# A change to a kernel

A Trainium2 kernel in raw Bass. Each change is traced through the code before it is run; then its result is given, and at the end why.

## The inputs

From the reference program:

~~~python
D_MODEL = 1024
BATCH = 1
SEQ = 256
DEPTH = 1
CHUNK = 64
N_META = 16
N_HEADS = 8
HEAD_DIM = 64
V_HEAD_DIM = 2 * HEAD_DIM
ATT_QK = N_HEADS * 2 * HEAD_DIM
ATT_V = N_HEADS * V_HEAD_DIM
CONV_CH = D_MODEL
CONV_K = 31
D_FF = 2816
FFN_CONV_K = 3
QB = 128
NEG_INF = -1e30
IN_COLS = 2 * ATT_QK + ATT_V + 2 * CONV_CH + 2 * D_MODEL
N_MEM = 256
EPS = 1e-6
NEG = -1e30
A_HEADS = 16
A_HEAD_DIM = 64
A_WIDTH = A_HEADS * A_HEAD_DIM
MOBA_BLOCK = 256
MOBA_TOPK = 3
MOBA_Q_CHUNK = 32
ROPE_THETA = 10000.0
B_HEADS = 8
B_KEY_DIM = 128
B_VAL_DIM = D_MODEL // B_HEADS
B_KEY_WIDTH = B_HEADS * B_KEY_DIM
B_VAL_WIDTH = B_HEADS * B_VAL_DIM
HGRN_CHUNK = 64
X_HEADS = 4
X_HEAD_DIM = D_MODEL // X_HEADS
FFN_HIDDEN = ((8 * D_MODEL + 3 * 256 - 1) // (3 * 256)) * 256
IN_WIDTHS = (A_WIDTH, A_WIDTH, A_WIDTH, B_KEY_WIDTH, B_KEY_WIDTH, B_VAL_WIDTH, B_VAL_WIDTH, D_MODEL, D_MODEL)
IN_WIDTH = A_WIDTH * 3 + B_KEY_WIDTH * 2 + B_VAL_WIDTH * 2 + D_MODEL * 2
def setup_inputs(seed=0):
    out = dict(first_inputs(seed))
    for name, value in second_inputs(seed + 1).items():
        if name != "x":
            out[name + "_2"] = value
    return out
def setup_inputs(seed=0):
    import zlib
    import numpy as np
    out = dict(_drawn_inputs(seed))
    spreads = {}
    factors = {'lambda_k1': 3.355,
     'lambda_q2': 3.542,
     'conv_dw_b': 3.691,
     'conv_ln_b': 6.857,
     'ffn_dw_b': 3.499,
     'norm_mix_g_2': 5.071,
     'hgrn_lb_logits_2': 3.103,
     'hgrn_norm_g_2': 8.0,
     'norm_x_g_2': 8.0,
     'norm_mem_g_2': 8.0,
     'norm_ffn_g_2': 16.42,
     'final_norm_g_2': 7.768}
    for name, (base, spread) in spreads.items():
        noise = np.random.default_rng([zlib.crc32(name.encode()), seed]).standard_normal(out[name].shape)
        drawn = base * np.exp(spread * noise) if base else spread * noise
        out[name] = __import__('jax').numpy.asarray(drawn.astype(out[name].dtype))
    for name, factor in factors.items():
        out[name] = (out[name] * factor).astype(out[name].dtype)
    return out
~~~

## The kernel

This version passes the check below. Parts that the changes do not touch are left out, as marked.

~~~python
from contextlib import ExitStack
import concourse.bass as bass
from concourse import mybir
F32 = mybir.dt.float32
F32R = mybir.dt.float32r
I32 = mybir.dt.int32
ALU = mybir.AluOpType
ACT = mybir.ActivationFunctionType
AX = mybir.AxisListType.X
P = 128
D = 1024
KB = D // P
SEQ = 256
META = 16
T1 = META + SEQ
LEAD = 2
Q0 = META - LEAD
TQ = T1 - Q0
# ... lines 19 to 21 left out
TAPS = 31
# ... lines 23 to 35 left out
TABLE = [
    ("norm_mix_w", KB), ("subln_w", 1), ("conv_dw_w", KB * TAPS), ("conv_dw_b", KB), ("conv_ln_w", KB),
# ... lines 38 to 43 left out
AT = {}
TABLE_W = 0
for _name, _w in TABLE:
    AT[_name] = TABLE_W
    TABLE_W += _w
PHASES = [
    ("heads1", 4, (0, 1, 2, 3, 0, 1, 2, 3), (2,) * 8),
    ("mem_v", 1, (0, 1, 2, 3), (2,) * 4),
# ... lines 52 to 58 left out
    ("heads2", 4, (0, 1, 2, 0, 1, 2, 1, 2), (2,) * 8),
    ("branch_a", 1, (0, 1, 2, 3), (2,) * 4),
    ("branch_b", 1, (0, 1, 2, 3), (2,) * 4),
    ("mix_out2", 1, (0, 1, 2, 3), (2,) * 4),
    ("cross_q", 1, (0, 1, 2, 3), (2,) * 4),
    ("cross_out", 1, (0, 1, 2, 3), (2,) * 4),
    ("up2", 5, (0, 1, 2, 3), (2,) * 4),
    ("up2_end", 1, (0, 1), (2,) * 2),
    ("down2", 2, (2, 3, 0, 1), (1,) * 4),
    ("down2_end", 1, (2, 3, 0), (1, 1, 4)),
]
SPLIT = ("heads1", "mem_v", "up1", "up1_end", "down1", "down1_end", "forget", "heads2", "mix_out2", "cross_q", "up2", "up2_end", "down2", "down2_end")
HIGH, LOW = 4, 6
# ... lines 72 to 78 stand in the diff
        chunk, done, landed, used = 0, 0, [0] * RING, [0] * 4
# ... lines 80 to 86 stand in the diff
            self.split_at[name] = split
            split += iters * len(slots) * (name in SPLIT) + SPARE * (name == "heads2")
            chunk += iters * len(slots)
            done += iters * sum(tiles)
            for s in slots:
                landed[s] += iters
            for b in banks:
                used[b] += iters
        self.chunks = chunk
    def landed(self, phase, i, c):
        _, _, landed, _, _, slots, _, _ = self.at[phase]
# ... lines 98 to 104 left out
    def done(self, phase, i, t):
        _, done, _, _, _, _, tiles, _ = self.at[phase]
        return i * sum(tiles) + (done + t + 1)
    def bank(self, phase, t):
        return self.at[phase][7][t]
    def before(self, phase, i, t):
        _, _, _, used, _, _, _, banks = self.at[phase]
        b = banks[t]
        return i * banks.count(b) + (1 + used[b] + banks[:t].count(b))
STREAM = Stream()
CREDITED = ("tile_read", "bank_full", "bank_read", "probs_ready", "level_ready", "decay_ready", "conv_ready", "act_ready")
INPUTS = {"mix1": 0, "mem": 1, "ffn1": 2, "mix2": 3, "mixed2": 4, "cross": 5, "ffn2": 6}
def credit(name):
    return 1 if name.startswith(CREDITED) else 0
BODY = {}
BODY[('tensor', 'heads1')] = {'kv_ready': 1, 'bank_read4': 4, 'probs_ready': 4, 'bank_read6': 4, 'bank_read7': 4}
BODY[('tensor', 'heads2')] = {'bank_read7': 4, 'khs_ready': 2, 'level_ready': 16, 'bank_read2': 2, 'bank_read3': 4, 'bank_read4': 4, 'probs_ready': 4, 'bank_read5': 4, 'bank_read6': 2}
# ... lines 122 to 128 stand in the diff
BODY[('vector', 'up2')] = {}
BODY[('gpsimd', 'up1')] = {'act_ready0': 2, 'hidden_high': 4, 'act_ready1': 2}
BODY[('gpsimd', 'heads2')] = {'decay_ready': 16}
BODY[('gpsimd', 'up2')] = {'hidden_high': 4}
class Tally:
    def __init__(self, engine):
        self.engine, self.base, self.inside, self.i, self.body = engine, {}, {}, None, {}
    def before(self, sem, k=1):
        v = self.now(sem)
        (self.base if self.i is None else self.inside)[sem.name] = \
            (self.base if self.i is None else self.inside).get(sem.name, 0 if self.i is not None else credit(sem.name)) + k
        return v
# ... lines 141 to 148 stand in the diff
    def enter(self, loop, i):
        self.i, self.loop, self.inside = i, loop, {}
        self.body = BODY.get((self.engine, loop), {})
    def leave(self, iters):
        check_body(self.engine, self.loop, self.inside, self.body)
        for name, k in self.inside.items():
            self.base[name] = self.base.get(name, credit(name)) + iters * k
        self.i = None
def check_body(engine, loop, found, stated):
    assert found == stated, (engine, loop, found)
def hold(eng, sem, value):
    if not (isinstance(value, int) and value <= 0):
        eng.wait_ge(sem, value)
def blocks_kernel(nc, a):
    ctx = ExitStack()
    with ctx:
# ... lines 165 to 170 left out
        def sem(name):
            return ctx.enter_context(nc.semaphore(name))
        ring = sb("ring", [P, RING, KB * CW])
        table = sb("table_sb", [P, TABLE_W])
        res = sb("res", [P, KB, T1])
        res2 = sb("res2", [P, KB, SEQ])
        xT = sb("xT", [P, KB, T1])
        sq = sb("sq", [P, KB, T1])
        k_mem = sb("k_mem", [P, KB, SEQ])
        v_mem = sb("v_mem", [P, 2, D])
        glu = sb("glu", [P, KB, TAPS - 1 + T1])
        conv = sb("conv", [P, KB, TQ])
        branch = sb("branch", [P, 3 * KB, TQ])
        gates, att = branch[:, 0:2 * KB, :], branch[:, 2 * KB:3 * KB, :]
        act = sb("act", [P, FT, SEQ])
        work = sb("work", [P, 4864])
        root = sb("root", [P, T1])
        rinv = sb("rinv", [P, T1])
        small = sb("small", [P, 96])
        parts = rounded("parts", [P, RING - HIGH, KB * CW], "ring", HIGH * KB * CW)
        x_high = rounded("x_high", [P, KB, T1], "xT")
        x_low = rounded("x_low", [P, KB, TQ], "glu")
        act_high = rounded("act_high", [P, FT, SEQ], "act")
        act_low = rounded("act_low", [P, FT, TQ], "branch")
        x_low1 = rounded("x_low1", [P, KB, T1], "act", KB * SEQ)
# ... lines 196 to 198 left out
        ps = ctx.enter_context(nc.psum_tensor("ps", [P, 8, 512], F32))
        def carve(region, at, *shape):
            n = 1
            for d in shape:
                n *= d
            flat = region[:, at:at + n]
            if len(shape) == 1:
                return flat
            if len(shape) == 2:
                return flat.rearrange("p (a b) -> p a b", b=shape[1])
            return flat.rearrange("p (a b c) -> p a b c", b=shape[1], c=shape[2])
        def col(name, j=0, n=1):
            return table[:, AT[name] + j:AT[name] + j + n] if isinstance(j, int) else \
                table[:, bass.ds(j + AT[name], n)]
        ones, ident = col("ones", 0, P), col("ident", 0, P)
        qT = carve(work, 0, 2, TQ)
        kT = carve(work, 516, 2, T1)
# ... lines 216 to 226 stand in the diff
        aM = carve(work, 256, HEADS, META)
        aMT = carve(work, 384, HEADS, LEAD)
        taps = carve(work, 0, 8, SEQ)
        silu_g = carve(work, 2048, 4, SEQ)
        actf = act[:, :, :].rearrange("p a b -> p (a b)")
        mem = carve(actf, 0, KB, SEQ)
        att_root = carve(actf, 2048, 2, 4 * TQ)
        vM = carve(actf, 4608, D)
        bT = conv_f = conv[:, :, :].rearrange("p a b -> p (a b)")
        bT = carve(conv_f, 0, HEADS, SEQ)
        gluf = glu[:, :, :].rearrange("p a b -> p (a b)")
        kh = carve(gluf, 0, HEADS, SEQ)
        attf = branch[:, :, :].rearrange("p a b -> p (a b)")[:, 2 * KB * TQ:3 * KB * TQ]
# ... lines 240 to 244 left out
        q_r = carve(work, 0, 2, SEQ)
        k_r = carve(work, 512, 2, SEQ)
        rope_t = carve(work, 1024, 2, SEQ)
        vA = carve(work, 1536, 2, CW)
        iN = carve(work, 2048, 2, CW)
        p2 = carve(work, 2560, 3 * P)
        p2T = carve(work, 2944, 3 * P)
        tanh_q = carve(work, 3328, 2, SEQ)
        qh = carve(work, 3840, 2, SEQ)
# ... lines 254 to 262 left out
        cos = carve(work, 4352, SEQ)
        sin = carve(work, 4608, SEQ)
        tanh_o = carve(actf, 4992, 2, SEQ)
        branch_t = carve(work, 0, 2, SEQ)
        head_root = carve(work, 512, 2, 4 * SEQ)
        rope_a, rope_b, rope_c = (carve(work, 3072 + SEQ * j, SEQ) for j in range(3))
# ... lines 269 to 271 left out
        pX = carve(work, 0, 2, SEQ)
        pXT = carve(work, 512, 2, SEQ)
        nmax, rsum, rden, coef = (small[:, 2 * j:2 * j + 2] for j in range(4))
        neg_lam, lam_t, sub_w = small[:, 8:9], small[:, 10:14], small[:, 14:15]
        m_max, m_sum = small[0:LEAD, 16:32], small[0:LEAD, 32:48]
        lb, one_lb, lb_t = small[:, 48:56], small[:, 56:64], small[:, 64:88]
        hgrn_g = small[:, 88:96]
        table_in, res_in, mem_in, pos_in, out_sent = (sem(n) for n in ("table_in", "res_in", "mem_in", "pos_in", "out_sent"))
        landed = [sem(f"chunk_landed{s}") for s in range(RING)]
        tile_done = sem("tile_done")
        tile_read = [sem(f"tile_read{b}") for b in range(4)]
        bank_full = {b: sem(f"bank_full{b}") for b in range(2, 8)}
        bank_read = {b: sem(f"bank_read{b}") for b in range(2, 8)}
        dve_step, act_step, pool_step = sem("dve_step"), sem("act_step"), sem("pool_step")
        consts_ready = sem("consts_ready")
        squared, rooted, normed = sem("squared"), sem("rooted"), sem("normed")
        max_ready, probs_ready = sem("max_ready"), sem("probs_ready")
        kv_ready = sem("kv_ready")
        conv_ready = sem("conv_ready")
        meta_shift, meta_exp, meta_probs, meta_T, meta_done = (sem(n) for n in ("meta_shift", "meta_exp", "meta_probs", "meta_T", "meta_done"))
        att_gated = sem("att_gated")
        centered, conv_root, conv_scaled, conv_act = (sem(n) for n in ("centered", "conv_root", "conv_scaled", "conv_act"))
        mixed = sem("mixed")
        tap0, gate_act = sem("tap0"), sem("gate_act")
        act_ready = [sem("act_ready0"), sem("act_ready1")]
        forget_ready, log_ready, cum_ready, lb_exp = sem("forget_ready"), sem("log_ready"), sem("cum_ready"), sem("lb_exp")
        angle_ready, rope_ready = sem("angle_ready"), sem("rope_ready")
        diff_ready, decay_ready, level_ready, khs_ready = (sem(n) for n in ("diff_ready", "decay_ready", "level_ready", "khs_ready"))
        hgrn_ready, tanh_ready = sem("hgrn_ready"), sem("tanh_ready")
        split_high, split_low = sem("split_high"), [sem("split_low0"), sem("split_low1")]
        x_high_ready, x_low_ready, hidden_high, hidden_low = (sem(n) for n in ("x_high_ready", "x_low_ready", "hidden_high", "hidden_low"))
        place_waited, diff_waited = sem("place_waited"), sem("diff_waited")
        def spread(x, width):
            return x.rearrange("p (j o) -> p j o", o=1).to_broadcast([x.shape[0], x.shape[1], width])
# ... lines 306 to 317 left out
        def _(sp):
            for k in range(0, KB, 2):
                sp.dma_start(res[:, k:k + 2, :], a["h_in"][:, k:k + 2, :]).then_inc(res_in, 16)
            for s in [*tile_read, *bank_full.values(), *bank_read.values(), probs_ready, level_ready, decay_ready, conv_ready, *act_ready]:
                sp.sem_inc(s, 1)
            last = [[] for _ in range(RING)]
            def load(phase, i, c, free):
                first, _, _, _, _, slots, _, _ = STREAM.at[phase]
                for sem_, value in free:
                    sp.wait_ge(sem_, value)
                sp.dma_start(ring[:, slots[c], :], a["weights"][i * len(slots) + (first + c)]).then_inc(landed[slots[c]], 16)
            def used(phase, i, c):
                if phase in SPLIT:
                    return [(split_low[0], STREAM.split(phase, i, c)), (split_low[1], STREAM.split(phase, i, c))]
                return [(tile_done, STREAM.done(phase, i, sum(STREAM.at[phase][6][:c + 1]) - 1))]
            for phase, iters, slots, tiles in PHASES:
# ... lines 334 to 342 left out
                for c in range(len(slots)):
                    last[slots[c]] = used(phase, iters - 1, c)
                    if phase == "branch_a" and c < SPARE:
                        last[slots[c]] += used("heads2", 3, 8 + c)
                    if phase in SPLIT:
                        done = STREAM.done(phase, iters - 1, sum(tiles[:c + 1]) - 1)
                        last[HIGH + STREAM.parity(phase, c)] = last[LOW + STREAM.parity(phase, c)] = [(tile_done, done)]
                if phase == "heads2":
                    last[X_SLOT] = [(tile_done, done)]
                    for slot in range(HIGH, RING):
                        last[slot] = last[slot] + used("heads2", 3, 9)
# ... lines 354 to 357 left out
        def _(pe):
            n = Tally("tensor")
            def tile(phase, i, t, moving, width, ready=None):
                b, c, e = STREAM.bank(phase, t), t // 2, t % 2
                slot = STREAM.at[phase][5][c]
                hold(pe, tile_read[b], STREAM.before(phase, i, t))
# ... lines 364 to 431 left out
            def split_chunk(phase, i, c, width, first=None, x_low=x_low):
                high, low = weight_parts(phase, c)
                banks = [STREAM.bank(phase, 2 * c + e) for e in range(2)]
                def products(es, w, x, begin=False, end=False, ready=None):
                    for k in range(KB):
                        if ready:
                            pe.wait_ge(ready, first + k + 1)
# ... lines 439 to 486 left out
                        split_tile("heads1", i, t, x_high, x_low1, TQ, Q0)
# ... lines 488 to 490 left out
                        split_tile("heads1", i, t, x_high, x_low1, T1)
                    else:
                        pe.wait_ge(x_low_ready, 2 * KB)
                        split_tile("heads1", i, t, mem_high, mem_low, SEQ)
# ... lines 495 to 520 left out
            def mem_v(t):
# ... lines 522 to 597 left out
            def rotate(i, src, t):
                hold(pe, bank_read[2], n.before(bank_read[2]))
                for b in range(2):
                    pe.wait_ge(tile_read[b], STREAM.before("heads2", i, t + b) + 1)
# ... lines 602 to 666 left out
            with pe.Fori(0, 4) as i:
                n.enter("heads2", i)
                def proj(t):
                    if t in (2, 3, 8, 9):
                        split_by_token("heads2", i, t, P * (t % 2), x_high, x_low2)
                    else:
                        split_tile("heads2", i, t, x_high, x_low2, SEQ)
# ... lines 674 to 708 left out
            for b in (2, 3):
                hold(pe, bank_read[b], n.now(bank_read[b]))
# ... lines 711 to 719 left out
            split_chunk("mix_out2", 0, 0, SEQ, first=INPUTS["mixed2"] * KB)
# ... lines 721 to 723 left out
            def scores_x(h):
# ... lines 725 to 727 left out
                pe.wait_ge(tile_read[b], STREAM.before("cross_q", 0, t) + 1)
# ... lines 729 to 741 left out
            def values_x(h):
                hold(pe, bank_read[5], n.now(bank_read[5]))
# ... lines 744 to 750 left out
            for h in range(4):
                split_chunk("cross_q", 0, h, SEQ, first=INPUTS["cross"] * KB if h == 0 else None)
# ... lines 753 to 762 left out
            hold(pe, bank_read[6], n.now(bank_read[6]))
# ... lines 764 to 768 left out
        def _(sc):
            n = Tally("scalar")
            def act_fn(out, src, fn, sem_, **kw):
                ins = sc.activation(out, src, fn, **kw)
                ins.then_inc(sem_, 1)
                n.before(sem_)
                return ins
            def copy_tile(phase, i, t, out, src, scale=1.0, fn=ACT.Copy):
                b = STREAM.bank(phase, t)
                sc.wait_ge(tile_done, STREAM.done(phase, i, t))
                sc.activation(out, src, fn, scale=scale).then_inc(tile_read[b], 1)
            def root_of_mean(bank, width, count, eps, out, sem_):
                sc.wait_ge(bank_full[bank], n.next(bank_full[bank]))
                sc.activation(out, ps[:, bank, 0:width], ACT.Sqrt, bias=col(eps), scale=1.0 / count).then_inc(sem_, 1)
# ... lines 783 to 790 left out
            def x_high_parts(dst, src, width, first):
                for k in range(KB):
                    sc.wait_ge(normed, first + k + 1)
                    sc.activation(dst[:, k, 0:width], src[:, k, 0:width], ACT.Copy).then_inc(x_high_ready, 1)
            sc.dma_start(table[:, :], a["table"]).then_inc(table_in, 16)
# ... lines 796 to 800 left out
            root_of_mean(4, T1, D, "eps6", root[:, :], rooted)
            sc.wait_ge(mem_in, 16)
            for k in range(KB):
                act_fn(k_mem[:, k, :], mem[:, k, :], ACT.Square, squared)
            x_high_parts(x_high, sq, T1, NORMS["mix1"] * KB)
            high_parts("heads1", 0, 0, None)
            high_parts("heads1", 0, 1, None)
            root_of_mean(4, SEQ, D, "eps6", root[:, 0:SEQ], rooted)
            x_high_parts(mem_high, k_mem, SEQ, NORMS["mem"] * KB)
            sc.wait_ge(consts_ready, 1)
            sc.activation(lam_t[:, 2:4], lam_t[:, 0:2], ACT.Exp).then_inc(lb_exp, 1)
            def exps1(u):
                width = META + P * (u % 2 + 1)
# ... lines 814 to 820 stand in the diff
                sc.wait_ge(bank_full[6], n.next(bank_full[6]))
                hold(sc, bank_full[7], n.now(bank_full[7]))
                sc.activation(a1M[0:META, :], ps[0:META, 6, 2 * P:3 * P], ACT.Copy)
                sc.activation(a1T[:, 0:P * (u % 2 + 1)], ps[:, 6, 0:P * (u % 2 + 1)], ACT.Copy).then_inc(bank_read[6], 1)
            def output1(i, u):
                h = u // 2
                sc.wait_ge(bank_full[7], n.next(bank_full[7]))
                sc.activation(att[:, i * 2 + h, LEAD + P * (u % 2):LEAD + P * (u % 2) + P], ps[:, 7, 0:P],
                              ACT.Copy).then_inc(bank_read[7], 1)
            with sc.Fori(0, 4) as i:
                n.enter("heads1", i)
                def ahead1(c):
                    high_parts("heads1", i, c + 2, STREAM.done("heads1", i, 2 * c + 1))
                def tanh1(t, out):
                    bk = STREAM.bank("heads1", t)
                    sc.wait_ge(tile_done, STREAM.done("heads1", i, t))
                    sc.activation(out, ps[:, bk, 0:out.shape[-1]], ACT.Tanh, scale=0.5).then_inc(tile_read[bk], 1)
                hold(sc, bank_full[4], n.before(bank_full[4], 4))
                for t in (0, 1):
                    copy_tile("heads1", i, t, qT[:, t, :], ps[:, STREAM.bank("heads1", t), 0:TQ], HD ** -0.5)
                ahead1(0)
                for t in (2, 3):
                    copy_tile("heads1", i, t, kT[:, t - 2, :], ps[:, STREAM.bank("heads1", t), 0:T1])
                ahead1(1)
                hold(sc, bank_full[7], n.now(bank_full[7]))
                copy_tile("heads1", i, 4, vN[:, 0, :], ps[:, STREAM.bank("heads1", 4), 0:CW])
                for t in range(4):
                    sc.wait_ge(tile_read[STREAM.bank("heads1", t)], STREAM.before("heads1", i, t) + 1)
                sc.activation(qM[:, bass.ds(i * 2, 2), :], qT[:, :, 0:LEAD], ACT.Copy)
                sc.activation(kM[:, bass.ds(i * 2, 2), :], kT[:, :, 0:META], ACT.Copy)
                sc.wait_ge(tile_done, STREAM.done("heads1", i, 5))
                bk = STREAM.bank("heads1", 5)
                sc.activation(vM[0:META, bass.ds(i * CW, CW)], ps[0:META, bk, CW:2 * CW], ACT.Copy)
                sc.activation(v_meta[0:META, :], ps[0:META, bk, CW:2 * CW], ACT.Copy).then_inc(kv_ready, 1)
# ... lines 855 to 861 stand in the diff
                turned1(0)
                exps1(1)
                ahead1(4)
                output1(i, 0)
                turned1(1)
                exps1(2)
                tanh1(10, gates[:, i * 2, :])
                tanh1(11, gates[:, i * 2 + 1, :])
                ahead1(5)
                output1(i, 1)
# ... lines 872 to 878 left out
                copy_tile("heads1", i, 14, k_mem[:, i * 2, :], ps[:, STREAM.bank("heads1", 14), 0:SEQ])
                output1(i, 3)
                copy_tile("heads1", i, 15, k_mem[:, i * 2 + 1, :], ps[:, STREAM.bank("heads1", 15), 0:SEQ])
# ... lines 882 to 885 left out
            sc.activation(sM[0:LEAD, :, :], sM[0:LEAD, :, :], ACT.Exp).then_inc(meta_exp, 1)
            def mem_v(t):
                copy_tile("mem_v", 0, t, v_mem[:, t % 2, t // 2 * CW:(t // 2 + 1) * CW],
                          ps[:, STREAM.bank("mem_v", t), 0:CW])
                if t in (1, 3):
                    high_parts("mem_v", 0, t // 2 + 2, STREAM.done("mem_v", 0, t))
            mem_v(0)
            mem_v(1)
            mem_v(2)
            sc.wait_ge(bank_full[6], n.next(bank_full[6]))
            sc.activation(aMT[0:META, :, :], ps[0:META, 6, 0:LEAD * HEADS].rearrange("p (h q) -> p h q", q=LEAD),
                          ACT.Copy).then_inc(meta_T, 1)
            mem_v(3)
            sc.wait_ge(bank_full[7], n.next(bank_full[7]))
            sc.activation(att[:, :, 0:LEAD], ps[:, 7, 0:LEAD * HEADS].rearrange("p (h q) -> p h q", q=LEAD),
                          ACT.Copy).then_inc(bank_read[7], 1)
            sc.wait_ge(bank_read[7], 1 + 4 * 4 + 1)
            for h in range(HEADS):
                act_fn(sq[:, h, 0:TQ], att[:, h, :], ACT.Square, squared)
                if h == 3:
                    mem_v(4)
            n.next(bank_full[4])
            for j in range(4):
                root_of_mean(4 + j, TQ, P, "eps6", att_root[:, 0, j * TQ:(j + 1) * TQ], bank_read[4 + j])
            mem_v(5)
            for j in range(4):
                root_of_mean(4 + j, TQ, P, "eps6", att_root[:, 1, j * TQ:(j + 1) * TQ], bank_read[4 + j])
            mem_v(6)
            mem_v(7)
            for k in range(KB):
                sc.wait_ge(centered, k + 1)
                act_fn(sq[:, k, 0:TQ], conv[:, k, :], ACT.Square, squared)
            n.next(bank_full[4])
            root_of_mean(5, TQ, D, "eps5", root[:, 0:TQ], bank_read[5])
            for k in range(KB):
                sc.wait_ge(conv_scaled, k + 1)
                sc.activation(conv[:, k, :], conv[:, k, :], ACT.Silu, scale=col("conv_ln_w", k),
                              bias=col("conv_ln_b", k)).then_inc(conv_act, 1)
# ... lines 924 to 932 left out
            def squares_of_sum(phase, src, then=None):
                for t in range(KB + 1):
# ... lines 935 to 937 left out
                    if t < KB:
                        b = STREAM.bank(phase, t)
                        sc.wait_ge(tile_read[b], STREAM.before(phase, 0, t) + 1)
                        act_fn(sq[:, t, 0:src(t).shape[-1]], src(t), ACT.Square, squared)
            squares_of_sum("mix_out1", lambda t: res[:, t, Q0:T1], "up1")
            root_of_mean(4, TQ, D, "eps6", root[:, 0:TQ], rooted)
            x_high_parts(x_high, sq, TQ, NORMS["ffn1"] * KB)
# ... lines 945 to 950 left out
            def ffn_taps(up, weights):
                def group(phase, i, j, g):
                    hold(sc, act_ready[g % 2], n.before(act_ready[g % 2], 2))
                    for e in range(4):
# ... lines 955 to 958 left out
                        act_fn(taps[:, 4 * (g % 2) + e, :], ps[:, bk, 0:SEQ], ACT.Identity, tap0,
                               scale=table[:, bass.ds(w * 3 + AT["ffn_dw_w"], 1)] if not isinstance(w, int) else col("ffn_dw_w", 3 * w),
                               bias=table[:, bass.ds(w + AT["ffn_dw_b"], 1)] if not isinstance(w, int) else col("ffn_dw_b", w))
                        if e == 1:
                            for x in range(2):
                                tx = 4 * (g % 2) * (phase == up) + x
                                sc.wait_ge(tile_read[STREAM.bank(phase, tx)], STREAM.before(phase, i, tx) + 1)
                                act_fn(silu_g[:, 2 * (g % 2) + x, :], taps[:, 4 * (g % 2) + x, :], ACT.Silu, gate_act)
# ... lines 967 to 976 left out
            def squares_after_down(down, src):
                for t in range(KB):
                    sc.wait_ge(tile_read[t // 2], STREAM.before(down + "_end", 0, t // 2) + 1)
                    act_fn(sq[:, t, 0:SEQ], src(t), ACT.Square, squared)
            def tables2():
# ... lines 982 to 985 left out
                sc.activation(lb_t[:, 0:16], lb_t[:, 0:16], ACT.Exp).then_inc(lb_exp, 1)
            down_high("down1", tables2)
            high_parts("forget", 0, 0, STREAM.done("down1_end", 0, 1))
            squares_after_down("down1", lambda t: res[:, t, META:T1])
# ... lines 990 to 996 left out
            for t in range(KB):
                copy_tile("forget", 0, t, bT[:, t, :], ps[:, STREAM.bank("forget", t), 0:SEQ], fn=ACT.Sigmoid)
                if t % 2 == 1:
                    c = t // 2
                    high_parts("forget" if c < 2 else "heads2", 0, c + 2 if c < 2 else c - 2, STREAM.done("forget", 0, t))
# ... lines 1002 to 1006 left out
            def decay(x):
                sc.wait_ge(diff_ready, n.next(diff_ready))
                reuse(x)
                sc.activation(el[:, x % 2, :], dl[:, x % 2, :], ACT.Exp).then_inc(decay_ready, 1)
            def cross_decay(i, h):
# ... lines 1012 to 1014 left out
                sc.activation(cross_e[:, 1, :], bh[:, P:SEQ], ACT.Exp).then_inc(decay_ready, 1)
# ... lines 1016 to 1027 left out
            def output2(i, s):
                sc.wait_ge(bank_full[6], n.now(bank_full[6]))
# ... lines 1030 to 1035 left out
            with sc.Fori(0, 4) as i:
                n.enter("heads2", i)
                def copy2(t, out, width=SEQ, **kw):
                    copy_tile("heads2", i, t, out, ps[:, STREAM.bank("heads2", t), 0:width], **kw)
                def ahead2(c):
                    high_parts("heads2", i, c + 2, STREAM.done("heads2", i, 2 * c + 1))
                def tanh2(t, out, sem_):
                    sc.wait_ge(tile_done, STREAM.done("heads2", i, t))
                    sc.activation(out, ps[:, STREAM.bank("heads2", t), 0:SEQ], ACT.Tanh, scale=0.5).then_inc(sem_, 1)
# ... lines 1045 to 1107 left out
            for sem_ in split_low:
                sc.wait_ge(sem_, STREAM.split("heads2", 3, 9))
# ... lines 1110 to 1117 left out
            def exps_x(h):
                sc.wait_ge(max_ready, n.next(max_ready))
                for blk in range(2):
                    ins = sc.activation(pX[:, blk, :], ps[:, 4, blk * SEQ:(blk + 1) * SEQ], ACT.Exp,
                                        bias=nmax[:, blk:blk + 1], accum_out=rsum[:, blk:blk + 1])
                ins.then_inc(bank_read[4], 1)
            def turned_x(h):
                sc.wait_ge(bank_full[5], n.next(bank_full[5]))
                hold(sc, bank_full[6], n.now(bank_full[6]))
# ... lines 1127 to 1156 left out
            def gates2(phase, i, g):
                for x in range(2):
                    t = 4 * (g % 2) * (phase == "up2") + x
                    bv = STREAM.bank(phase, t + 2)
                    hold(sc, tile_read[bv], STREAM.before(phase, i, t + 2))
                    b = STREAM.bank(phase, t)
                    sc.wait_ge(tile_done, STREAM.done(phase, i, t))
                    sc.activation(silu_g[:, 2 * (g % 2) + x, :], ps[:, b, 0:SEQ], ACT.Silu).then_inc(tile_read[b], 1)
# ... lines 1165 to 1174 left out
        def _(ve):
            n = Tally("vector")
            def step(ins):
                ins.then_inc(dve_step, 1)
                ve.wait_ge(dve_step, n.next(dve_step))
# ... lines 1180 to 1191 left out
            ve.memset(glu[:, :, 0:TAPS - 1], 0.0)
            norm(T1, lambda k: res[:, k, :], lambda k: sq[:, k, :], "norm_mix_w", 1)
            x_low_parts(x_low1, sq, x_high, T1, "mix1")
# ... lines 1195 to 1197 left out
            step(ve.reduce_sum(lam_t[:, 0:1], lam[:, 0:HD], AX))
            ve.reduce_sum(lam_t[:, 1:2], lam[:, 2 * HD:3 * HD], AX).then_inc(consts_ready, 1)
            cw = col("conv_dw_w", 0, KB * TAPS)
            step(ve.tensor_scalar(cw, cw, 0.5, None, ALU.mult))
            step(ve.tensor_scalar(sub_w, col("subln_w"), 1.0 - LAMBDA_INIT, None, ALU.mult))
            norm(SEQ, lambda k: mem[:, k, :], lambda k: k_mem[:, k, :], "norm_mem_g_2", 2)
            x_low_parts(mem_low, k_mem, mem_high, SEQ, "mem")
            ve.wait_ge(lb_exp, 1)
            step(ve.tensor_tensor(neg_lam, lam_t[:, 3:4], lam_t[:, 2:3], ALU.subtract))
            step(ve.tensor_scalar(neg_lam, neg_lam, -LAMBDA_INIT, None, ALU.add))
            def maxima1(u):
                width = META + P * (u % 2 + 1)
                ve.wait_ge(bank_full[4], n.next(bank_full[4]))
                step(ve.memset(ps[0:CHUNK, 4:6, width - CHUNK:width], NEG))
                ve.tensor_reduce(nmax, ps[:, 4:6, 0:width], AX, ALU.max, negate=True).then_inc(max_ready, 1)
            def combine1(u):
# ... lines 1214 to 1223 stand in the diff
                ve.wait_ge(tile_read[g], STREAM.before("heads1", i, 6 + h) + 1)
# ... lines 1225 to 1274 stand in the diff
                top = m_max[:, m * HEADS:(m + 1) * HEADS]
# ... lines 1276 to 1289 stand in the diff
                  .then_inc(centered, 1)
            def gate_heads(g):
                heads = att[:, 4 * g:4 * g + 4, :].rearrange("p h t -> p (h t)")
                r_g = att_root[:, g, :]
                step(ve.reciprocal(r_g, r_g))
                step(ve.scalar_tensor_tensor(heads, heads, sub_w, r_g, ALU.mult, ALU.mult))
                ve.scalar_tensor_tensor(heads, gates[:, 4 * g:4 * g + 4, :].rearrange("p h t -> p (h t)"), 1.0, heads,
                                        ALU.add, ALU.mult).then_inc(att_gated, 1)
            ve.wait_ge(bank_read[7], 1 + 4 * 4 + 1 + 2)
            gate_heads(0)
            ve.wait_ge(bank_read[5], 1 + 2 + 1)
            step(ve.reciprocal(rinv[:, 0:TQ], root[:, 0:TQ]))
            for k in range(KB):
                ve.tensor_tensor(conv[:, k, :], conv[:, k, :], rinv[:, 0:TQ], ALU.mult).then_inc(conv_scaled, 1)
            gate_heads(1)
            ve.wait_ge(att_gated, 2)
            for t in range(KB):
                b = STREAM.bank("conv_out", t)
                ve.wait_ge(tile_done, STREAM.done("conv_out", 0, t))
                ve.scalar_tensor_tensor(xT[:, t, 0:TQ], gates[:, KB + t, :], 1.0, ps[:, b, 0:TQ], ALU.add, ALU.mult)\
                  .then_inc(tile_read[b], 1)
                ve.wait_ge(tile_read[b], STREAM.before("conv_out", 0, t) + 1)
                ve.tensor_tensor(xT[:, t, 0:TQ], xT[:, t, 0:TQ], att[:, t, :], ALU.add).then_inc(mixed, 1)
            def add_tiles(phase, dst, width, then=None):
                for t in range(KB + 1):
# ... lines 1315 to 1317 left out
                    if t < KB:
                        b = STREAM.bank(phase, t)
                        ve.wait_ge(tile_done, STREAM.done(phase, 0, t))
                        ve.scalar_tensor_tensor(dst(t), ps[:, b, 0:width], HALF[phase], dst(t), ALU.mult, ALU.add)\
                          .then_inc(tile_read[b], 1)
# ... lines 1323 to 1332 left out
            add_tiles("mix_out1", lambda t: res[:, t, Q0:T1], TQ, "up1")
            norm(TQ, lambda k: res[:, k, Q0:T1], lambda k: sq[:, k, 0:TQ], "norm_ffn_w", 3)
            x_low_parts(x_low, sq, x_high, TQ, "ffn1")
# ... lines 1336 to 1340 left out
            def group1(phase, i, j, g):
                for e in range(4):
# ... lines 1343 to 1345 left out
                    acc = taps[:, 4 * (g % 2) + e, :]
                    def tap(k):
                        return table[:, bass.ds(w * 3 + (AT["ffn_dw_w"] + k), 1)] if not isinstance(w, int) else \
                            col("ffn_dw_w", 3 * w + k)
                    ve.wait_ge(tap0, n.next(tap0))
                    step(ve.scalar_tensor_tensor(acc, ps[:, b, 1:SEQ + 1], tap(1), acc, ALU.mult, ALU.add))
                    ve.scalar_tensor_tensor(acc, ps[:, b, 2:SEQ + 2], tap(2), acc, ALU.mult, ALU.add)\
                      .then_inc(tile_read[b], 1)
                    if e >= 2:
                        ve.wait_ge(tile_read[b], STREAM.before(phase, i, t) + 1)
                        ve.wait_ge(gate_act, n.next(gate_act))
                        ve.tensor_tensor(branch[:, j + (e - 2), 0:SEQ], silu_g[:, 2 * (g % 2) + e - 2, :], acc, ALU.mult)\
# ... lines 1358 to 1366 left out
            def add_down(down, dst):
                for b in range(4):
                    ve.wait_ge(tile_done, STREAM.done(down + "_end", 0, 2 + b))
                    ve.tensor_tensor(dst(b), ps[:, b, :].rearrange("p (t s) -> p t s", s=SEQ), dst(b), ALU.add)\
                      .then_inc(tile_read[b], 1)
            def tables1():
# ... lines 1373 to 1376 left out
                step(ve.tensor_scalar(turns, ang, 0.15915494309189535, MAGIC, ALU.mult, ALU.add))
                step(ve.tensor_scalar(turns, turns, -MAGIC, None, ALU.add))
                for part in TWO_PI:
                    step(ve.scalar_tensor_tensor(ang, turns, -part, ang, ALU.mult, ALU.add))
                ve.tensor_scalar(sin, ang, -PI_IN, PI_IN, ALU.max, ALU.min).then_inc(angle_ready, 1)
                step(ve.tensor_scalar(ang, ang, 1.5707963267948966, None, ALU.add))
                step(ve.tensor_scalar(over, ang, 3.141592653589793, -6.283185307179586, ALU.is_gt, ALU.mult))
                step(ve.tensor_tensor(ang, ang, over, ALU.add))
# ... lines 1385 to 1390 left out
                step(ve.tensor_tensor(lb_t[:, 16:24], lb_t[:, 0:8], lb_t[:, 8:16], ALU.add))
                step(ve.reciprocal(lb_t[:, 16:24], lb_t[:, 16:24]))
                step(ve.tensor_tensor(lb, lb_t[:, 0:8], lb_t[:, 16:24], ALU.mult))
                step(ve.tensor_scalar(one_lb, lb, -1.0, 1.0, ALU.mult, ALU.add))
# ... lines 1395 to 1397 left out
            add_down("down1", lambda b: res[:, 2 * b:2 * b + 2, META:T1])
            norm(SEQ, lambda k: res[:, k, META:T1], lambda k: res2[:, k, :], "norm_final_w", 4)
# ... lines 1400 to 1403 left out
            for t in range(KB):
                b = STREAM.bank("forget", t)
                ve.wait_ge(tile_read[b], STREAM.before("forget", 0, t) + 1)
                step(ve.tensor_scalar(bT[:, t, :], bT[:, t, :], one_lb[:, t:t + 1], lb[:, t:t + 1], ALU.mult, ALU.add))
                step(ve.tensor_scalar(kh[:, t, :], bT[:, t, :], -KEY_SCALE, KEY_SCALE, ALU.mult, ALU.add))
                ve.tensor_scalar(bT[:, t, :], bT[:, t, :], LOG_MIN, None, ALU.max).then_inc(forget_ready, 1)
                if t % 2 == 1:
                    low_v("forget" if t < 4 else "heads2", 0, t // 2 + 2 if t < 4 else t // 2 - 2)
            ve.wait_ge(log_ready, 1)
            with ve.Fori(0, HEADS) as i:
                n.enter("cumulate", i)
                for half in range(2):
                    part = bT[:, i, half * P:half * P + P]
                    ins = ve.tensor_tensor_scan(part, ones, part, 0.0, ALU.mult, ALU.add)
                ins.then_inc(cum_ready, 1)
# ... lines 1419 to 1435 left out
            def place(l, bank, at, sem_):
                m = LEVELS[l]
                ve.sem_inc(place_waited, 1)
                ins = ve.copy_predicated(halves(diag, m)[:, :, 1, :], masks[:, l, :].rearrange("p (b m) -> p b m", m=m),
                                         ps[:, bank, at:at + P].rearrange("p (b m) -> p b m", m=m))
                ins.then_inc(sem_, 1)
# ... lines 1442 to 1459 left out
            def rope2(x, bank):
# ... lines 1461 to 1464 left out
                ve.tensor_tensor(x, x, rope_t, ALU.add).then_inc(bank_read[bank], 1)
            def maxima2(j):
# ... lines 1467 to 1470 left out
                ve.tensor_reduce(nmax[:, 0:1], ps[:, 4, 0:P], AX, ALU.max, negate=True).then_inc(max_ready, 1)
                ve.tensor_reduce(nmax[:, 1:2], ps[:, 4, P:3 * P], AX, ALU.max, negate=True).then_inc(max_ready, 1)
            def normalise2():
# ... lines 1474 to 1476 left out
                ve.tensor_scalar(p2[:, P:3 * P], p2[:, P:3 * P], rden[:, 1:2], None, ALU.mult).then_inc(probs_ready, 1)
            def silu2(i, t, x, tanh, out):
                b = STREAM.bank("heads2", t)
                ve.wait_ge(tanh_ready, n.next(tanh_ready))
                ve.scalar_tensor_tensor(out, tanh, 1.0, ps[:, b, 0:SEQ], ALU.add, ALU.mult).then_inc(tile_read[b], 1)
# ... lines 1482 to 1486 left out
            with ve.Fori(0, 4) as i:
# ... lines 1488 to 1491 left out
                ve.wait_ge(tile_read[1], STREAM.before("heads2", i, 1) + 1)
# ... lines 1493 to 1533 left out
            def gate_a(ts):
                for t in ts:
                    b = STREAM.bank("branch_a", t)
                    ve.wait_ge(tile_done, STREAM.done("branch_a", 0, t))
                    ve.scalar_tensor_tensor(xT[:, t, 0:SEQ], gates[:, t, 0:SEQ], 1.0, ps[:, b, 0:SEQ], ALU.add, ALU.mult)\
                      .then_inc(tile_read[b], 1)
# ... lines 1540 to 1554 left out
            for t in range(KB):
                b = STREAM.bank("branch_b", t)
                ve.wait_ge(tile_done, STREAM.done("branch_b", 0, t))
                ve.scalar_tensor_tensor(branch_t[:, t % 2, :], gates[:, KB + t, 0:SEQ], 1.0, ps[:, b, 0:SEQ], ALU.add, ALU.mult)\
                  .then_inc(tile_read[b], 1)
                ve.wait_ge(tile_read[b], STREAM.before("branch_b", 0, t) + 1)
                ve.tensor_tensor(sq[:, t, 0:SEQ], xT[:, t, 0:SEQ], branch_t[:, t % 2, :], ALU.add).then_inc(mixed, 1)
# ... lines 1562 to 1573 left out
            for h in range(4):
# ... lines 1575 to 1580 left out
                ve.tensor_scalar(pX[:, 1, :], pX[:, 1, :], rden[:, 1:2], None, ALU.mult).then_inc(probs_ready, 1)
# ... lines 1582 to 1584 left out
            def group2(phase, i, j, g):
                for x in range(2):
                    t = 4 * (g % 2) * (phase == "up2") + x
                    b, bg = STREAM.bank(phase, t + 2), STREAM.bank(phase, t)
                    ve.wait_ge(tile_read[bg], STREAM.before(phase, i, t) + 1)
                    ve.wait_ge(tile_done, STREAM.done(phase, i, t + 2))
                    ve.tensor_tensor(branch[:, j + x, 0:SEQ], silu_g[:, 2 * (g % 2) + x, :], ps[:, b, 0:SEQ], ALU.mult)\
                      .then_inc(tile_read[b], 1)
# ... lines 1593 to 1604 left out
        def _(gp):
# ... lines 1606 to 1637 left out
            def made2(phase, i, g):
                for t in (4 * g + 2, 4 * g + 3):
                    gp.wait_ge(tile_read[STREAM.bank(phase, t)], STREAM.before(phase, i, t) + 1)
# ... lines 1641 to 1754 left out
~~~

## The check

Each version is built for the chip and then run in the instruction-level simulator with its race detector on. The run must end, and the outputs must be finite and agree with the reference within bounds. A version can fail by a data race, a semaphore race, a deadlock, NaN or inf, wrong values, a read of memory that it has not written, or a refusal by the build. The simulator fills memory that was never written with NaN and refuses most reads of bytes that still belong to an earlier tile.

## Change 1, to the kernel above

~~~diff
--- before.py
+++ after.py
@@ -72,7 +72,8 @@
 X_SLOT = 3
 SPARE = 2
 HALF_CHUNK = KB * P
-TWO_BANKS = ("heads2",)
+BANKS = {"heads1": (0, 1, 2) * 5 + (1,), "mem_v": (0, 1, 2, 0, 1, 2, 0, 1), "heads2": (0, 1) * 8}
+CONV_BANK = 3
 class Stream:
     def __init__(self):
         self.at, self.split_at, split = {}, {}, 0
@@ -80,7 +81,7 @@
         for name, iters, slots, tiles in PHASES:
             banks = []
             if not name.startswith("down"):
-                banks = [t % (2 if name in TWO_BANKS else 4) for t in range(sum(tiles))]
+                banks = list(BANKS.get(name, [t % 4 for t in range(sum(tiles))]))
             elif name.endswith("end"):
                 banks = [0, 1, 2, 3]
             self.at[name] = (chunk, done, tuple(landed), tuple(used), iters, slots, tiles, banks)
@@ -122,7 +123,7 @@
 BODY[('scalar', 'heads1')] = {'bank_full4': 4, 'max_ready': 4, 'probs_ready': 4, 'bank_full6': 4, 'bank_full7': 4}
 BODY[('scalar', 'up1')] = {'act_ready0': 2, 'tap0': 8, 'gate_act': 4, 'act_ready1': 2}
 BODY[('scalar', 'heads2')] = {'bank_full7': 4, 'diff_ready': 14, 'level_ready': 16, 'bank_full4': 4, 'max_ready': 8, 'bank_full3': 4, 'bank_full5': 4, 'bank_full6': 4}
-BODY[('vector', 'heads1')] = {'bank_full4': 4, 'dve_step': 78, 'bank_read4': 4, 'bank_full6': 4, 'conv_ready': 2}
+BODY[('vector', 'heads1')] = {'bank_full4': 4, 'dve_step': 79, 'bank_read4': 4, 'bank_full6': 4, 'conv_ready': 2}
 BODY[('vector', 'up1')] = {'tap0': 8, 'dve_step': 8, 'gate_act': 4}
 BODY[('vector', 'cumulate')] = {}
 BODY[('vector', 'heads2')] = {'tanh_ready': 4, 'decay_ready': 16, 'bank_full2': 2, 'dve_step': 24, 'bank_full7': 4, 'bank_read7': 4, 'bank_full3': 4, 'bank_read3': 2, 'bank_full4': 4, 'bank_read4': 4}
@@ -141,8 +142,8 @@
     def next(self, sem, k=1):
         self.before(sem, k)
         return self.now(sem)
-    def now(self, sem):
-        v = self.base.get(sem.name, credit(sem.name))
+    def now(self, sem, but=0):
+        v = self.base.get(sem.name, credit(sem.name)) - but
         if self.i is not None:
             v = self.i * self.body.get(sem.name, 0) + (v + self.inside.get(sem.name, 0))
         return v
@@ -216,11 +217,11 @@
         vN = carve(work, 1060, 2, CW)
         v_meta = carve(work, 1572, CW)
         tanh_b = carve(work, 2596, 2, T1)
-        E1 = carve(work, 3140, 2, T1)
+        lead_t = carve(work, 3140, LEAD, 2, TAPS)
+        lead_s = carve(work, 3140 + 2 * LEAD * TAPS, 2, LEAD)
         a1 = carve(work, 3684, T1)
         a1T = carve(work, 3956, 2 * P)
         a1M = carve(work, 4212, P)
-        conv_odd = carve(work, 4340, TQ)
         qM = carve(work, 4598, HEADS, LEAD)
         kM = carve(work, 4614, HEADS, META)
         sM = carve(work, 0, 2 * HEADS, META)
@@ -814,7 +815,7 @@
                 sc.wait_ge(max_ready, n.next(max_ready))
                 hold(sc, probs_ready, n.before(probs_ready))
                 for m in range(2):
-                    ins = sc.activation(E1[:, m, 0:width], ps[:, 4 + m, 0:width], ACT.Exp, bias=nmax[:, m:m + 1],
+                    ins = sc.activation(ps[:, 4 + m, 0:width], ps[:, 4 + m, 0:width], ACT.Exp, bias=nmax[:, m:m + 1],
                                         accum_out=rsum[:, m:m + 1])
                 ins.then_inc(bank_read[4], 1)
             def turned1(u):
@@ -855,7 +856,7 @@
                 sc.activation(vN[:, 1, :], ps[:, bk, 0:CW], ACT.Copy).then_inc(tile_read[bk], 1)
                 ahead1(2)
                 exps1(0)
-                hold(sc, tile_read[STREAM.bank("heads1", 9)], STREAM.before("heads1", i, 9))
+                hold(sc, tile_read[STREAM.bank("heads1", 9)], STREAM.before("heads1", i, 6))
                 tanh1(6, tanh_b[:, 0, :])
                 tanh1(7, tanh_b[:, 1, :])
                 ahead1(3)
@@ -1214,10 +1215,10 @@
                 width = META + P * (u % 2 + 1)
                 ve.wait_ge(bank_read[4], n.next(bank_read[4]))
                 step(ve.reciprocal(rden, rsum))
-                step(ve.tensor_tensor(coef[:, 0:1], rden[:, 1:2], neg_lam, ALU.mult))
+                step(ve.tensor_scalar(coef[:, 0:1], rden[:, 1:2], neg_lam, None, ALU.mult))
                 hold(ve, bank_full[6], n.before(bank_full[6]))
-                step(ve.tensor_scalar(a1[:, 0:width], E1[:, 0, 0:width], rden[:, 0:1], None, ALU.mult))
-                ve.scalar_tensor_tensor(a1[:, 0:width], E1[:, 1, 0:width], coef[:, 0:1], a1[:, 0:width],
+                step(ve.tensor_scalar(a1[:, 0:width], ps[:, 4, 0:width], rden[:, 0:1], None, ALU.mult))
+                ve.scalar_tensor_tensor(a1[:, 0:width], ps[:, 5, 0:width], coef[:, 0:1], a1[:, 0:width],
                                         ALU.mult, ALU.add).then_inc(probs_ready, 1)
             def glu1(i, h):
                 b, g = STREAM.bank("heads1", 8 + h), STREAM.bank("heads1", 6 + h)
@@ -1225,50 +1226,54 @@
                 ve.wait_ge(tile_done, STREAM.done("heads1", i, 8 + h))
                 ve.scalar_tensor_tensor(glu[:, i * 2 + h, TAPS - 1:TAPS - 1 + T1], tanh_b[:, h, :], 1.0,
                                         ps[:, b, 0:T1], ALU.add, ALU.mult).then_inc(tile_read[b], 1)
-            def conv1(j, first=0, end=TAPS):
-                def w(k):
-                    return table[:, bass.ds(j * TAPS + (AT["conv_dw_w"] + k), 1)]
-                def u(k):
-                    return glu[:, j, Q0 + k:Q0 + k + TQ]
-                sums = [conv[:, j, :], conv_odd]
-                if first == 0:
-                    hold(ve, conv_ready, n.now(conv_ready))
-                    ve.tensor_scalar(sums[0], u(0), w(0), table[:, bass.ds(j + AT["conv_dw_b"], 1)], ALU.mult, ALU.add)\
-                      .then_inc(dve_step, 1)
-                    n.next(dve_step)
-                    ve.tensor_scalar(sums[1], u(1), w(1), None, ALU.mult).then_inc(dve_step, 1)
-                else:
-                    n.before(dve_step, -1)
-                for k in range(max(first, 2), end):
-                    ve.wait_ge(dve_step, n.now(dve_step))
-                    ve.scalar_tensor_tensor(sums[k % 2], u(k), w(k), sums[k % 2], ALU.mult, ALU.add).then_inc(dve_step, 1)
-                    n.next(dve_step)
-                ve.wait_ge(dve_step, n.next(dve_step))
+            def conv_lead(j):
+                w = table[:, bass.ds(j * TAPS + AT["conv_dw_w"], 2 * TAPS)].rearrange("p (t k) -> p t k", k=TAPS)
+                for l in range(LEAD):
+                    ins = ve.tensor_tensor(lead_t[:, l, :, :], glu[:, bass.ds(j, 2), Q0 + l:Q0 + l + TAPS], w, ALU.mult)
+                step(ins)
+                step(ve.reduce_sum(lead_s, lead_t.rearrange("p l t k -> p t l k"), AX))
+                bias = table[:, bass.ds(j + AT["conv_dw_b"], 2)]
+                step(ve.tensor_tensor(conv[:, bass.ds(j, 2), 0:LEAD], lead_s, spread(bias, LEAD), ALU.add))
+            def conv_taps(j, first, end):
+                for k in range(first, end):
+                    for h in range(2):
+                        w = table[:, bass.ds((j + h) * TAPS + (AT["conv_dw_w"] + k), 1)]
+                        u = glu[:, j + h, META + k:META + k + SEQ]
+                        acc = ps[:, CONV_BANK, h * SEQ:(h + 1) * SEQ]
+                        if k == 0:
+                            hold(ve, conv_ready, n.now(conv_ready))
+                            ve.tensor_scalar(acc, u, w, table[:, bass.ds(j + (h + AT["conv_dw_b"]), 1)], ALU.mult, ALU.add)\
+                              .then_inc(dve_step, 1)
+                            n.before(dve_step)
+                        elif k < TAPS - 1:
+                            ve.wait_ge(dve_step, n.now(dve_step, 1))
+                            ve.scalar_tensor_tensor(acc, u, w, acc, ALU.mult, ALU.add).then_inc(dve_step, 1)
+                            n.before(dve_step)
+                        else:
+                            ve.wait_ge(dve_step, n.now(dve_step, 1 - h))
+                            ve.scalar_tensor_tensor(conv[:, j + h, LEAD:TQ], u, w, acc, ALU.mult, ALU.add)\
+                              .then_inc(conv_ready, 1)
                 if end == TAPS:
-                    ve.tensor_tensor(sums[0], sums[0], sums[1], ALU.add).then_inc(conv_ready, 1)
-                    n.before(conv_ready)
-            def pair1(i):
-                maxima1(0)
-                combine1(0)
-                maxima1(1)
-                combine1(1)
-                glu1(i, 0)
-                glu1(i, 1)
-                ve.wait_ge(tile_read[STREAM.bank("heads1", 9)], STREAM.before("heads1", i, 9) + 1)
-                conv1(i * 2, 0, 8)
-                maxima1(2)
-                combine1(2)
-                conv1(i * 2, 8, 16)
-                maxima1(3)
-                combine1(3)
-                conv1(i * 2, 16, TAPS)
+                    n.before(conv_ready, 2)
+            def pair1(i, taps):
+                taps(0, 15)
+                for u in range(4):
+                    maxima1(u)
+                    taps(15 + 4 * u, 16 + 4 * u)
+                    combine1(u)
+                    if u == 1:
+                        glu1(i, 0)
+                        glu1(i, 1)
+                    taps(16 + 4 * u, 19 + 4 * u)
             n.next(bank_full[4], 2)
+            pair1(0, lambda first, end: None)
             with ve.Fori(0, 3) as i:
                 n.enter("heads1", i)
-                pair1(i)
-                conv1(i * 2 + 1)
+                ve.wait_ge(tile_read[STREAM.bank("heads1", 9)], STREAM.before("heads1", i, 9) + 1)
+                conv_lead(i * 2)
+                pair1(i + 1, lambda first, end: conv_taps(i * 2, first, end))
                 n.leave(3)
-            pair1(3)
+            ve.wait_ge(tile_read[STREAM.bank("heads1", 9)], STREAM.before("heads1", 3, 9) + 1)
             ve.wait_ge(bank_full[4], n.next(bank_full[4]))
             for m in range(2):
                 s_m = ps[0:LEAD, 4 + m, 0:HEADS * META].rearrange("p (h k) -> p h k", k=META)
@@ -1276,14 +1281,15 @@
                 step(ve.tensor_reduce(top, s_m, AX, ALU.max))
                 ve.tensor_tensor(sM[0:LEAD, m * HEADS:(m + 1) * HEADS, :], s_m, spread(top, META), ALU.subtract)\
                   .then_inc(meta_shift, 1)
-            conv1(7, 0, 10)
+            conv_lead(6)
+            conv_taps(6, 0, 5)
             ve.wait_ge(meta_exp, 1)
             step(ve.reduce_sum(m_sum, sM[0:LEAD, :, :], AX))
             step(ve.reciprocal(m_sum, m_sum))
             step(ve.tensor_tensor(sM[0:LEAD, :, :], sM[0:LEAD, :, :], spread(m_sum, META), ALU.mult))
             ve.scalar_tensor_tensor(aM[0:LEAD, :, :], sM[0:LEAD, HEADS:, :], neg_lam[0:LEAD, :], sM[0:LEAD, 0:HEADS, :],
                                     ALU.mult, ALU.add).then_inc(meta_probs, 1)
-            conv1(7, 10, TAPS)
+            conv_taps(6, 5, TAPS)
             ve.wait_ge(bank_full[4], n.next(bank_full[4], 3))
             for k in range(KB):
                 ve.scalar_tensor_tensor(conv[:, k, :], ps[:, 4, 0:TQ], -1.0 / D, conv[:, k, :], ALU.mult, ALU.add)\
~~~

### Trace

1. The hunks, in order.
 - `BANKS` gives heads1 `(0,1,2)*5+(1,)`, mem_v `0,1,2,0,1,2,0,1`, and heads2 as before. `CONV_BANK = 3`.
 - `banks` is taken from that table.
 - The vector heads1 `dve_step` goes from 78 to 79.
 - `now` gains `but`.
 - `E1` and `conv_odd` leave `work`; `lead_t` and `lead_s` enter at 3140.
 - `exps1` writes its exponentials in place in PSUM banks 4 and 5.
 - The scalar hold before `tanh1(6)` uses `before(…, 6)`.
 - `combine1` reads PSUM and makes `coef` by `tensor_scalar`.
 - `conv1` becomes `conv_lead` and `conv_taps`, with accumulators in bank 3, one pair behind.
 - The meta tail uses channels 6 and 7.

2. Bank counts. In heads1, bank 0 holds tiles 0, 3, 6, 9, 12 (5); bank 1 holds 1, 4, 7, 10, 13, 15 (6); bank 2 holds 2, 5, 8, 11, 14 (5). `before` uses `banks.count(b)`, and `used[b] += iters` runs per entry, so iteration i, tile 9 gives 5i+1+3. mem_v starts with used = 20, 24, 20, 0. Every printed consumer goes through `STREAM.bank` and `STREAM.before`. Bank 3 keeps only its credit of 1, which its next phase expects.

3. Does each chunk still have two distinct banks? Heads1 pairs are (0,1), (2,0), (1,2), (0,1), (2,0), (1,2), (0,1), (2,1); mem_v pairs are (0,1), (2,0), (1,2), (0,1). All are distinct.

4. The scalar hold. `bank("heads1", 9)` is 0, and `before(i, 6)` is 5i+3, covering the previous iteration's tile 9 and this one's tiles 0 and 3. The latter two are copied earlier on scalar. `before(i, 9)` would have counted tile 6, which this engine reads afterwards. The previous `glu1` is therefore finished with `tanh_b`, and there is no self-wait.

5. Can three banks deadlock? Tile 9 needs tile 6, read after `exps1(0)`. Tile 11 needs tile 8, read by `glu1` after `combine1(1)`, which needs `exps1(1)`, scores 1 and transpose 0. Tile 13 needs tile 10, read after `exps1(2)`. Scalar's own sequence puts `exps1(1)` before `ahead1(4)`, and `exps1(2)` before `tanh1(10)`. That agrees with the tensor engine issuing those scores before the tiles. In mem_v, tile 7 needs tile 4, which scalar reads after `bank_full[7]`. The tensor order is left out; no printed line closes a cycle.

6. The step count. `conv_lead` makes 3. Taps 0..29 make 2 each, 60. Four `maxima1` make 4, and four `combine1` at 3 make 12. The sum is 79, as stated. `conv_ready` is 2, and `bank_full4`, `bank_read4` and `bank_full6` are 4 each. The pulled-out `pair1(0)` adds 4 to the bases and the loop adds 12, so the total of 16 matches the scalar loop.

7. Tap coverage. `taps(0,15)`, then (15,16)(16,19), (19,20)(20,23), (23,24)(24,27), (27,28)(28,31): every k from 0 to 30 occurs once. The tail gives 0..5 and 5..31.

8. Is a stale accumulator possible with `n.now(dve_step, 1)`? The Trainium skill's VectorE page warns that the drain does not make a same-engine read-after-write safe without a semaphore. At k=1, h=0, the last two increments are (0,0) and (0,1), so waiting for all but one covers (0,0). At h=1 the last two are (0,1) and (1,0), so (0,1) is covered. At k=30, h=0 leaves out only (29,1), and h=1 waits for everything through `but=0`. After `maxima1` or `combine1`, a full `step` has passed.

9. Reuse of bank 3. At k=0 the hold on `conv_ready` is 1, 3, 5 in the loop and 1+3·2 = 7 in the tail. Each value covers both final reads of the preceding pair. The first value is the SP credit.

10. Is `glu` written before `conv_lead`? The wait on tile 9 is `before(i, 9)+1`, raised by `glu1(i, 1)`; tile 8's write precedes it on the strict-FIFO VectorE queue. In the loop `pair1(i+1)` writes other channels while channels 2i and 2i+1 are read. After it, tile 9 of iteration 3 is awaited before channel 6.

11. Shapes and values. `lead_t` takes 124 columns, 3140..3264, and `lead_s` 4 more, below `a1` at 3684. The products are [P,2,31] for l = 0, 1, reduced to [P,2,2] in (t, l) order and added to the bias spread to [P,2,2]. Main outputs start at `META + k`, which equals Q0+2+k. Both tap paths use the weights already scaled by 0.5, and the bias enters once. The unsignalled first product is covered by the later `step(ins)`.

12. Operand legality. `scalar_tensor_tensor(acc, u, w, acc)` has one PSUM tensor input. `combine1` reads bank 4 alone, then bank 5 with SBUF `a1`. All PSUM writes are fp32. The PSUM page states the limit of one PSUM tensor input for VectorE, and it is kept. `neg_lam` is a [P,1] scalar.

13. Does anything overwrite banks 4 and 5 before `combine1` reads them? `bank_read4` rises when the exponentials are written, and `combine1` waits on it before reading. The next `maxima1` memset follows `combine1` on VectorE behind completed steps, although the final `scalar_tensor_tensor` read is signalled only by `probs_ready`. The following memset waits on `bank_full4`, so it depends on the tensor engine too. A scores matmul gated by `bank_read4` alone would collide. The tensor engine also waits four times on `probs_ready` per iteration. The printed scalar order `turned1(0)`, `exps1(1)`, `output1(0)`, `turned1(1)`, `exps1(2)` fits transpose u before scores u+1, in which case `probs_ready` protects the bank. The deciding issue order is left out.

14. The tail. Meta scores in bank 4 follow the last in-loop transposes, which needed `probs_ready`. `conv_lead(6)` writes only 3140..3268 of `work`, clear of `sM` and `aM`. `conv_ready` reaches 1+8, channel order unchanged.

15. Weighing. Counts, accumulator ordering, bank accounting and shapes all close. The riskiest new access is `combine1` reading `ps[:, 4]` and `ps[:, 5]` after `bank_read4` was given. Its closure rests on the tensor engine's `probs_ready` wait preceding the next scores, which the scalar order suggests but no printed tensor line shows. No printed line yields a fault, so the forecast is a pass, with a bank race as the main alternative.

Verdict before the run: it passes the check (chance of passing: 72 in 100).

### Result

The version passed the check. It also gave the right result on a Trainium2 chip.

## Why change 1 passed

A near version deadlocked:

~~~text
DeadlockException: Deadlock detected!
simulate(): machine quiescent with 44 timeline(s) still parked — deadlock:
  core 0 I-1011: parked on SemWait { wait: SyncWait { sync_type: semaphore, id: 114, ant_name: Some("tile_read0"), wait_mode: sem_ge_reg, wait_value: None, wait_reg: Some("PE_tmp_1008") }, receive_overhead_ns: 29 }
  core 0 I-1028: par
~~~

From that version to this one:

~~~diff
--- before.py
+++ after.py
@@ -857,5 +857,5 @@
                 ahead1(2)
                 exps1(0)
-                hold(sc, tile_read[STREAM.bank("heads1", 9)], STREAM.before("heads1", i, 9))
+                hold(sc, tile_read[STREAM.bank("heads1", 9)], STREAM.before("heads1", i, 6))
                 tanh1(6, tanh_b[:, 0, :])
                 tanh1(7, tanh_b[:, 1, :])
~~~

The riskiest line is the scalar hold before `tanh1(6)`. It protects `tanh_b`: the previous `glu1` must finish reading before scalar rewrites it. With the new `BANKS`, heads1 bank 0 carries tiles 0, 3, 6, 9 and 12, and `STREAM.bank("heads1", 9)` is 0. The passing hold uses `before("heads1", i, 6)` = 5i+3: the credit, 5i earlier reads, and this iteration's tiles 0 and 3. Scalar copies both before the hold, and the 5i reads include the last iteration's tile 9, raised by `glu1`. The hold can therefore be met, and it still orders the reuse.

The near version asked for `before("heads1", i, 9)` = 5i+4, which is 4 at i = 0. The fourth count comes from tile 6, read by `tanh1(6, …)` on the same engine behind that hold. Scalar then waits for its own later instruction. The message's first parked wait is on `tile_read0`, through a register named `PE_tmp_1008`. That is likely the tensor engine at tile 9, which also needs 4. The message does not print the value.

In the kernel before the change, tile 9 shared bank 1 with tiles 1 and 5, both already copied, while tile 6 was in bank 2; `before(…, 9)` was safe there. The deciding rule comes from the code.

The trace in hindsight. The forecast was right. Step 4 decided it: it gave 5i+3 against a value that counts tile 6, and concluded "there is no self-wait", which is what the near run confirms by failing.

Step 2 is false in "Every printed consumer goes through `STREAM.bank` and `STREAM.before`": `add_down` uses `ps[:, b, :]` and `tile_read[b]` directly, and `rotate` indexes `tile_read[b]`. Neither is in heads1 or mem_v, so nothing breaks.

Steps 5, 13 and 14 leaned on tensor lines left out. The passing run settles their deadlock doubts and shows no bank race in the simulator; the tensor order itself stays unprinted. Step 15 called the `combine1` reads the riskiest access, whereas the near version broke at the hold.

To carry over. When tiles are moved to other banks, recount every hold that borrows a bank's read count for a different buffer, and check that no counted read is issued later by the engine that holds.
